# A change to a kernel

A Trainium2 kernel in raw Bass. Each change is traced through the code before it is run; then its result is given, and at the end why.

## The inputs

From the reference program:

~~~python
D_MODEL = 1024
BATCH = 1
SEQ = 512
DEPTH = 2
CHUNK = 64
N_META = 16
Q_BLOCK = 128
HEAD_DIM = 64
DIFF_WIDTH = D_MODEL // 2
FOX_WIDTH = D_MODEL - DIFF_WIDTH
DIFF_HEADS = DIFF_WIDTH // (2 * HEAD_DIM)
FOX_HEADS = FOX_WIDTH // HEAD_DIM
ROT_DIM = HEAD_DIM // 4
ROPE_THETA = 500000.0
RMS_EPS = 1e-6
SUBLN_EPS = 1e-5
COL_SIZES = (DIFF_WIDTH, DIFF_WIDTH, DIFF_WIDTH, DIFF_WIDTH,
             FOX_WIDTH, FOX_WIDTH, FOX_WIDTH, FOX_HEADS, FOX_WIDTH)
D_IN = 4 * DIFF_WIDTH + 4 * FOX_WIDTH + FOX_HEADS
DEPTH_2 = 1
MEM_LEN = 256
NSA_HEADS = 8
NSA_KV_HEADS = 2
NSA_GROUP = NSA_HEADS // NSA_KV_HEADS
SB_HEADS = 8
MIX_WIDTH = (NSA_HEADS + SB_HEADS) * HEAD_DIM
CMP_LEN = 32
CMP_STRIDE = 16
CMP_HIDDEN = 256
SEL_BLOCK = 64
SEL_TOPK = 16
WINDOW = 512
ROT_DIM_2 = HEAD_DIM // 4
MEM_HEADS = 4
D_FF = 2816
NORM_EPS = 1e-6
NEG = -1e30
FORCE_SCORE = 1e4
KV_W = NSA_KV_HEADS * HEAD_DIM
IN_COLS = sum(IN_SPLITS)
_drawn_inputs = setup_inputs
def setup_inputs(seed=0):
    out = dict(first_inputs(seed))
    for name, value in second_inputs(seed + 1).items():
        if name != "x":
            out[name + "_2"] = value
    return out
def setup_inputs(seed=0):
    import zlib
    import numpy as np
    out = dict(_drawn_inputs(seed))
    spreads = {}
    factors = {'forget_bias': 3.593,
     'subln_gain': 5.716,
     'nsa_q_norm_2': 8.0,
     'nsa_kc_norm_2': 8.0,
     'nsa_ks_norm_2': 8.0,
     'nsa_kw_norm_2': 8.0,
     'cmp_pos_k_2': 8.0,
     'cmp_pos_v_2': 3.254,
     'mem_x_norm_2': 8.0,
     'mem_kv_norm_2': 8.0,
     'mem_q_norm_2': 8.0,
     'mem_k_norm_2': 8.0,
     'ffn2_norm_2': 3.24}
    for name, (base, spread) in spreads.items():
        noise = np.random.default_rng([zlib.crc32(name.encode()), seed]).standard_normal(out[name].shape)
        drawn = base * np.exp(spread * noise) if base else spread * noise
        out[name] = __import__('jax').numpy.asarray(drawn.astype(out[name].dtype))
    for name, factor in factors.items():
        out[name] = (out[name] * factor).astype(out[name].dtype)
    return out
~~~

## The kernel

This version passes the check below. Parts that the changes do not touch are left out, as marked.

~~~python
import math
from contextlib import ExitStack
import numpy as np
import concourse.bass as bass
from concourse import mybir
F32 = mybir.dt.float32
F32R = mybir.dt.float32r
I32 = mybir.dt.int32
ALU = mybir.AluOpType
ACT = mybir.ActivationFunctionType
AX = mybir.AxisListType
D = 1024
T = 512
M = 16
L = M + T
KT = 8
FT = 22
NEG = -(2.0 ** 100)
CW = 1056
LN_EXP = "natural_log_exp_and_others"
# ... lines 21 to 26 stand in the diff
    c = []
    for l in range(2):
# ... lines 29 to 35 left out
        c += [(("vb0", l, half), 1024, True) for half in range(2)]
        c += [(("wout", l, k), 1024, True) for k in range(8)]
    def ffn(st):
# ... lines 39 to 44 stand in the diff
    c += [(("kc", 0), 1024, True), (("kc", 1), 1024, True)]
    for k in range(4):
# ... lines 47 to 54 left out
    c += [(("mo", half), 1024, True) for half in range(2)]
    return c + ffn("ffn2")
CHUNKS = chunk_list()
CHUNK = {key: i for i, (key, _, _) in enumerate(CHUNKS)}
# ... lines 59 to 65 stand in the diff
                  ("mean", 128), ("blk", 128), ("rot", 128), ("freq", 1), ("cos", L), ("sin", L),
                  ("strictT", 128), ("tri", 128), ("negone", 128), ("cmpadd", 128), ("cmp01", 128)]:
# ... lines 68 to 87 left out
class Signal:
    counting = True
    def __init__(self, sem):
        self.sem, self.n, self.at = sem, 0, Values()
# ... lines 92 to 100 left out
    def now(self):
        return self.sem, self.n
# ... lines 103 to 108 left out
class Waits:
    def __init__(self, e):
        self.e, self.seen = e, {}
    def wait_ge(self, sem, value):
        if value > self.seen.get(sem, 0):
            self.e.wait_ge(sem, value)
            self.seen[sem] = value
def program(nc, wstream, wpairs, w1, xT, memT, pos, const, param, out):
# ... lines 117 to 120 left out
    with ctx:
        def sem(name):
            return ctx.enter_context(nc.semaphore(name))
        def signal(name):
            return Signal(sem("s_" + name))
        def sb(name, shape, dt=F32, at=None):
            return (at or ctx).enter_context(nc.sbuf_tensor(name, shape, dt))
        tile, rows, sums, rot = signal("tile"), signal("rows"), signal("sums"), signal("rot")
        score, flip, pv, turn, one_mm = signal("score"), signal("flip"), signal("pv"), signal("turn"), signal("one_mm")
        w_hi, x_hi, sq, a_out = signal("w_hi"), signal("x_hi"), signal("sq"), signal("a_out")
        prob, a_flip, a_end, a_one = signal("prob"), signal("a_flip"), signal("a_end"), signal("a_one")
        acc, x_norm, v_lo, v_out, roped = signal("acc"), signal("x_norm"), signal("v_lo"), signal("v_out"), signal("roped")
        peak, v_flip, mixed, v_end, v_one = signal("peak"), signal("v_flip"), signal("mixed"), signal("v_end"), signal("v_one")
        w_lo, x_lo, p_meta, p_one = signal("w_lo"), signal("x_lo"), signal("p_meta"), signal("p_one")
        s_hi, s_lo, w_sum = signal("s_hi"), signal("s_lo"), signal("w_sum")
# ... lines 136 to 142 left out
        d_pair = [sem(f"d_pair{i}") for i in range(9)]
# ... lines 144 to 157 left out
        wh = [sb(f"wh{i}", [128, CW], F32R) for i in range(2)]
        wl = [sb(f"wl{i}", [128, CW], F32R) for i in range(2)]
# ... lines 160 to 176 left out
        PS = ctx.enter_context(nc.psum_tensor("ps", [128, 8 * 512], F32))
        ffn_mem = ExitStack()
        HF = sb("HF", [128, 20 * T], at=ffn_mem)
# ... lines 180 to 185 stand in the diff
        xh1, xl1 = (sb(n, [128, KT, L], F32R, at=swap) for n in ("xh1", "xl1"))
        swap.close()
# ... lines 188 to 266 left out
        def claim(on, b, n, *until):
            for k in range(b, b + n):
                for s in freed[k]:
                    on.wait_ge(*s)
                freed[k] = until
            return PS[:, 512 * b:512 * (b + n)]
        def split_cols(ap, halves, m):
            return ap.rearrange("p (a b) -> p a b", a=halves)[:, :, 0:m]
        def three(ap, halves):
            return ap.rearrange("p (a b) -> p a b", a=halves)
        pair_raw = raw + rawx + [HF[:, 4 * T:6 * T], HF[:, 6 * T:8 * T], xs[:, :, :].rearrange("p a b -> p (a b)")]
        pair_wh, pair_wl = wh + whx, wl + wlx
# ... lines 279 to 285 left out
        HOME = homes()
        HOLDS = {"11": "11", "12": "12", "22": "22", "a": "a", "b": "11", "c": "21", "d": "12"}
        def pair_free(st, u, role):
# ... lines 289 to 291 left out
            return [s_hi[st, u, i], s_lo[st, u, i]] + also
        def slot_was(st, u, s):
            for v in range(u - 1, -1, -1):
                for role, at in HOME[v].items():
# ... lines 296 to 302 stand in the diff
            return [tile[st + "u", PLAIN - 1]] if s < 6 else [s_ for s_ in early_room(st)]
        def early_room(st):
            return [tile["wout", 1, 7]] if st == "ffn1" else [v_out["mo", 7], v_lo["ffn1", "act", 21],
# ... lines 306 to 327 stand in the diff
            number = 0 if st == "ffn1" else PAIRS
            for u in range(PAIRS):
                for j, role in enumerate(QUARTERS):
                    s = HOME[u][role]
                    for s_ in slot_was(st, u, s):
                        on.wait_ge(*s_)
                    e.dma_start(pair_raw[s][:, 0:1024], wpairs[number + u, j]).then_inc(d_pair[s], 16)
        def pair_loaded(st, u, role):
# ... lines 336 to 341 stand in the diff
                    was = PART[CHUNKS[c - 2][0]]
                    on.wait_ge(*w_hi[was])
                    on.wait_ge(*low_part(was))
                for s in raw_handed(c):
                    on.wait_ge(*s)
                n = CHUNKS[c][1]
                src = wstream[offs[c]:offs[c + 1]].rearrange("(p n) -> p n", p=128)
                e.dma_start(raw[c % 2][:, 0:n], src).then_inc(d_raw[c % 2], 16)
# ... lines 350 to 353 left out
        def split_hi(e, on, p):
            if p >= len(PARTS):
                return
            c = CHUNK[PARTS[p]]
            n = CHUNKS[c][1]
            on.wait_ge(d_raw[c % 2], 16 * (c // 2 + 1))
            if p >= 2:
                on.wait_ge(*tile[PARTS[p - 2]])
            for s in half_handed(p):
                on.wait_ge(*s)
            e.activation(wh[p % 2][:, 0:n], raw[c % 2][:, 0:n], ACT.Copy).then_inc(*w_hi(p))
        def split_lo(e, on, p):
            if p >= len(PARTS):
                return
            c = CHUNK[PARTS[p]]
            n = CHUNKS[c][1]
            on.wait_ge(*w_hi[p])
            e.tensor_tensor(wl[p % 2][:, 0:n], raw[c % 2][:, 0:n], wh[p % 2][:, 0:n].bitcast(F32),
                            ALU.subtract).then_inc(*w_lo(p))
        def low_part(p):
            if PARTS[p] in V_SPLIT:
                return s_lo[PARTS[p]]
            return w_lo[p]
        def split_lo_dve(e, on, p):
            c = CHUNK[PARTS[p]]
            on.wait_ge(*w_hi[p])
            e.tensor_tensor(wl[p % 2][:, 0:1024], raw[c % 2][:, 0:1024], wh[p % 2][:, 0:1024].bitcast(F32),
                            ALU.subtract).then_inc(*s_lo(*PARTS[p]))
# ... lines 382 to 385 left out
        def early_tile(e, on, key, o, n, x_hi_of, x_lo_of, src, between=None):
            p = PART[key]
            hh, ll = wh[p % 2], wl[p % 2]
            th, tl = src
            m = n // 2
            on.wait_ge(*w_hi[p])
# ... lines 392 to 402 left out
        def feature_tile(e, on, key, o, n, c0, x, src=None, nk=KT, col=None, last=True, between=None):
            p = PART[key]
            hh, ll = wh[p % 2], wl[p % 2]
# ... lines 406 to 410 left out
            for i in range(halves):
                for k in range(nk):
# ... lines 413 to 415 left out
                    w0 = 128 * k if col is None else 512 * k + 128 * col
# ... lines 417 to 423 left out
        def part_of_tile(e, on, key, o, half, lo, hi, x, c0, src):
            p = PART[key]
            hh, ll = wh[p % 2], wl[p % 2]
# ... lines 427 to 438 left out
        def norm_pe(e, on, st, n, halves, k0, a0, extra=None):
# ... lines 440 to 461 left out
        def turned_scale_pe(e, on, st, firsts, r, of=(0, 2, 4, 6)):
# ... lines 463 to 472 left out
        bank, turns = {}, {}
        def pair(key, of=(0, 2, 4, 6)):
# ... lines 475 to 510 left out
        def swap_rows(e, on, key):
            i, n, made = swap_source(key)
# ... lines 513 to 537 left out
                e.tensor_tensor(KA[:, c, :], u, v, ALU.add).then_inc(*roped(*key, "add", 1))
            else:
                e.tensor_tensor(u, u, v, ALU.add).then_inc(*roped(*key, "add", 1))
# ... lines 541 to 545 left out
        def query_high_act(e, on, key):
            src, to = query_parts(key)
# ... lines 548 to 551 left out
        def query_low_dve(e, on, key):
            kind, l, c = key
            src, to = query_parts(key)
# ... lines 555 to 648 left out
        def token_pe(e, on, v, l, ncols, x, firsts, until, src=None, of=tuple(range(8))):
# ... lines 650 to 906 left out
                self.key, self.lows, self.tile = of.get("key"), of.get("lows"), of.get("tile")
# ... lines 908 to 1500 left out
        def residual_pe(e, on, name, x, n, c0, put, src=None):
# ... lines 1502 to 1516 left out
        def wout_blocks(e, on, l, c, ks, last=False):
# ... lines 1518 to 1587 left out
        def parts_pool(e, on, first, last):
            for q in range(PART[first], PART[last] + 1):
                split_lo(e, on, q + 2)
# ... lines 1591 to 1613 left out
        def hidden(f, lo=0, hi=T):
            if f < 20:
                return HF[:, f * T + lo:f * T + hi]
            return xs[:, :, :].rearrange("p a b -> p (a b)")[:, (f - 20) * T + lo:(f - 20) * T + hi]
        flat = scratch[:, :, :].rearrange("p a b -> p (a b)")
        tflat, xflat = (t[:, :, :].rearrange("p a b -> p (a b)") for t in (tmpn, xb))
        ends, gates_ = flat[:, 0:2048], xflat[:, 0:1024]
        second, fifth = tflat[:, 0:512], tflat[:, 512:1024]
# ... lines 1622 to 1624 left out
        B11, B12, B21, B22 = (normal[:, 4 * i:4 * i + 4, 256 * j:256 * j + 256] for i in range(2) for j in range(2))
# ... lines 1626 to 1632 left out
        def mixed_dve(e, on, st):
            r, _ = token_scale(st)
            def low(i):
# ... lines 1636 to 1671 left out
        def pair_high(e, on, st, q):
# ... lines 1673 to 1677 left out
            e.activation(pair_wh[half_at(st, q)][:, 0:1024], src[:, 0:1024], ACT.Copy).then_inc(*s_hi(st, u, i))
        def pair_low(e, on, st, q):
            u, i = q // 7, q % 7
            on.wait_ge(*pair_ready(st, u, i))
            on.wait_ge(*s_hi[st, u, i])
            src, s = pair_raw[HOME[u][HOLDS[SLOTS[i]]]], half_at(st, q)
            e.tensor_tensor(pair_wl[s][:, 0:1024], src[:, 0:1024], pair_wh[s][:, 0:1024].bitcast(F32),
                            ALU.subtract).then_inc(*s_lo(st, u, i))
        def pair_sum(e, on, st, u, name):
# ... lines 1687 to 1693 left out
            elif name == "c":
                on.wait_ge(*pair_loaded(st, u, "11"))
                on.wait_ge(*w_sum[st, "a", u])
                dst, x, y = of["21"], of["21"], of["11"]
            elif name == "b":
                on.wait_ge(*w_sum[st, "c", u])
                on.wait_ge(*s_hi[st, u, 0])
                on.wait_ge(*s_lo[st, u, 0])
                dst, x, y = of["11"], of["11"], of["a"]
            else:
                on.wait_ge(*w_sum[st, "b", u])
                on.wait_ge(*s_hi[st, u, 2])
                on.wait_ge(*s_lo[st, u, 2])
                dst, x, y = of["12"], of["12"], of["11"]
            e.tensor_tensor(dst, x, y, ALU.add).then_inc(*w_sum(st, name, u))
        def pairs_pe(e, on, st):
            for q in range(7 * PAIRS):
# ... lines 1711 to 1713 left out
                on.wait_ge(*x_hi[st, "x", i])
                on.wait_ge(*v_lo[st, "x", i])
                on.wait_ge(*s_hi[st, u, i])
                on.wait_ge(*s_lo[st, u, i])
                for half in range(2):
                    o = PS[:, 512 * b + 256 * half:512 * b + 256 * half + 256]
                    for k in range(4):
                        w0 = 512 * half + 128 * k
                        r = mm3(e, o, pair_wh[s][:, w0:w0 + 128], pair_wl[s][:, w0:w0 + 128],
                                XSh[:, i, 256 * k:256 * k + 256], XSl[:, i, 256 * k:256 * k + 256], k == 0, k == 3)
                r.then_inc(*tile(st, "pair", u, i))
        def pair_gates(e, on, st, u):
            if u:
                on.wait_ge(*v_out[st, "hidden", u - 1])
# ... lines 1728 to 1731 left out
            e.activation(three(gates_, 4), three(ends, 4)[:, :, 0:256], ACT.Silu).then_inc(*a_out(st, "pair", u))
        def pairs_act(e, on, st):
            n = 7 * PAIRS
            for q in range(n):
                u, i = q // 7, q % 7
                if i == 1:
                    if u:
                        on.wait_ge(*v_out[st, "two", u - 1])
                    on.wait_ge(*tile[st, "pair", u, 0])
                    e.activation(alone, pair_out(u, 0), ACT.Copy).then_inc(*a_out(st, "first", u))
                if q + 3 < n:
                    pair_high(e, on, st, q + 3)
# ... lines 1744 to 1751 stand in the diff
                on.wait_ge(*tile[st, "pair", u, i])
                for s in ready:
# ... lines 1754 to 1759 left out
            def products(u):
                f = PLAIN + 2 * u
                on.wait_ge(*a_out[st, "pair", u])
                e.tensor_tensor(three(hidden(f, 0, 1024), 4), three(gates_, 4), three(ends, 4)[:, :, 256:512],
                                ALU.mult).then_inc(*v_out(st, "hidden", u))
# ... lines 1765 to 1767 left out
            for q in range(n):
# ... lines 1769 to 1788 left out
                if q + 3 < n:
                    pair_low(e, on, st, q + 3)
# ... lines 1791 to 1797 stand in the diff
            j = f % OUTER
            return t[:, j // 2, 512 * (j % 2):512 * (j % 2) + 512]
        def act_made(st, f):
            if f < PLAIN:
                return v_out[st, "gated", f]
            return v_out[st, "hidden", (f - PLAIN) // 2]
        def act_high(e, on, st, f):
            on.wait_ge(*(tile[st, "pair", PAIRS - 1, f // 2] if f < OUTER else tile[st + "k", f - OUTER]))
            on.wait_ge(*act_made(st, f))
            e.activation(act_at(XSh, f), hidden(f), ACT.Copy).then_inc(*x_hi(st, "act", f))
        def act_low(e, on, st, f):
            on.wait_ge(*x_hi[st, "act", f])
            on.wait_ge(*act_made(st, f))
            e.tensor_tensor(act_at(XSl, f), hidden(f), act_at(XSh, f).bitcast(F32), ALU.subtract).then_inc(
                *v_lo(st, "act", f))
        def acts_due(f):
# ... lines 1814 to 1819 stand in the diff
            for f in range(PLAIN):
                ps = claim(on, pair((st, f)), 2, v_out[st, "up", f])
                for s, part in enumerate(("g", "u")):
                    total = None
                    if f == 0 and s == 1 and st == "ffn2":
                        total = lambda: norm_pe(e, on, st, T, 1, pair(st), SUMMED(st))
                    feature_tile(e, on, (st + part, f), three(ps, 2)[:, s:s + 1, :], T, M, normed(st), between=total)
# ... lines 1827 to 1832 stand in the diff
                on.wait_ge(*v_lo[st, "act", f])
                if f < OUTER:
                    p = PART[st + "k", f]
                    on.wait_ge(*w_hi[p])
# ... lines 1837 to 1843 left out
            for m in range(KT):
                p = PART[st + "d", m]
                on.wait_ge(*w_hi[p])
                on.wait_ge(*w_lo[p])
                for f in range(OUTER, FT):
                    w0 = 128 * (f - OUTER)
# ... lines 1850 to 1852 left out
        def ffn_act(e, on, st):
# ... lines 1854 to 1860 left out
            for f in range(PLAIN):
# ... lines 1862 to 1867 left out
                e.activation(xb[:, f % 2, 0:T], xb[:, f % 2, 0:T], ACT.Silu).then_inc(*a_out(st, "silu", f))
                if f + 2 < PLAIN:
                    split_hi(e, on, PART[st + "g", f + 1] + 2)
# ... lines 1871 to 1876 stand in the diff
                split_hi(e, on, PART[st + "k", f] + 2)
                if st == "ffn1" and f == OUTER - 2:
# ... lines 1879 to 1886 left out
        def ffn_dve(e, on, st):
            r, scaled = token_scale(st)
            on.wait_ge(*scaled)
            normal_rows, low, turn_ = mixed_dve(e, on, st)
# ... lines 1891 to 1900 left out
            def product(f):
                on.wait_ge(*v_out[st, "up", f])
                on.wait_ge(*a_out[st, "silu", f])
                e.tensor_tensor(hidden(f), xb[:, f % 2, 0:T], tmpn[:, f % 2, 0:T], ALU.mult).then_inc(
# ... lines 1905 to 1932 left out
            pair_sum(e, on, st, 0, "b")
            pair_low(e, on, st, 2)
# ... lines 1935 to 1940 stand in the diff
                    act_low(e, on, st, g)
                if st == "ffn1":
# ... lines 1943 to 1950 left out
            for m in range(KT):
# ... lines 1952 to 1957 left out
                if st == "ffn1":
                    gained_lo(e, on, "mix", m, h[:, m, M:L], P_("g_mix", m, m + 1), xh[:, m, M:L], xl[:, m, M:L])
                    add_square(e, on, "mix", m, T)
        def ffn_pool(e, on, st):
            if st == "ffn1":
# ... lines 1963 to 1970 stand in the diff
            res, rest = [], v
            for j in range(3):
# ... lines 1973 to 1980 left out
        def rotary_dve(e, on):
            ang, kk_, mm_ = scratch[:, 0, 0:T], scratch[:, 1, 0:T], scratch[:, 3, 0:T]
            count = [0]
            def then(r):
                count[0] += 1
                r.then_inc(*v_one("angle", count[0]))
                on.wait_ge(*v_one.now())
# ... lines 1988 to 1998 left out
            on.wait_ge(*v_one.now())
# ... lines 2000 to 2089 left out
            e.tensor_tensor(u, u, v, ALU.add).then_inc(*roped(*key, "add"))
# ... lines 2091 to 2111 left out
        def hooks_dve(e, on, j, between=None):
# ... lines 2113 to 2359 left out
        ONE_BANK = 7
# ... lines 2361 to 2598 left out
                e.tensor_copy(SPh[:, a % 2, j, 0:n], SPt[:, k % 3, 0:n]).then_inc(*p_one("sb", a, j))
# ... lines 2600 to 2659 left out
            e.tensor_tensor(total, total, late_square(m), ALU.add).then_inc(*acc("ffn2", m))
# ... lines 2661 to 2845 left out
        def gpsimd(e, on):
            e.memset(xm[:, :, :].bitcast(F32), 0.0).then_inc(*p_one("meta rows"))
# ... lines 2848 to 2866 left out
        def load_layer(e, on, l, first):
            for j in range(len(FEATS)):
                stop = CHUNK["dq", l, 0] + j + 4
                load_weights(e, on, first, stop)
                first = stop
                if FEATS[j][0][0] == "d":
                    swap_rows(e, on, (FEATS[j][0], l, FEATS[j][1]))
            for stop, heads in ((CHUNK["va1", l, 0], KEYS[0:2]), (CHUNK["gate", l, 4], KEYS[2:5]),
                                (CHUNK["wout", l, 2], KEYS[5:])):
                load_weights(e, on, first, stop)
                first = max(first, stop)
# ... lines 2878 to 2880 left out
        def sync(e, on):
# ... lines 2882 to 2895 left out
            on.wait_ge(*v_out["ffn1", "hidden", PAIRS - 1])
# ... lines 2897 to 2903 left out
            for t in range(2, 8):
                load_weights(e, on, at, CHUNK["nq", 0] + t + 2)
                at = CHUNK["nq", 0] + t + 2
                load_w1(e, on, t)
            load_weights(e, on, at, CHUNK["wout2", 2])
# ... lines 2909 to 2918 stand in the diff
        count = Counted()
        Signal.counting = True
# ... lines 2921 to 2982 left out
def rows(w):
    return w.reshape(w.shape[0] // 128, 128, w.shape[1]).transpose(1, 0, 2)
# ... lines 2985 to 2991 left out
    at, out = 0, []
# ... lines 2993 to 2996 left out
def weights(a):
    out = []
    for l in range(2):
        dq, dk, dv, dg, fq, fk, fv, ff, fg = pieces_of(a["w_in"][l], (512,) * 7 + (8, 512))
        for d, f in ((dq, fq), (dk, fk)):
            for pair in zip(by_cols(d), by_cols(f)):
                out += pair
        out += by_halves(dv[:, 0:256]) + by_halves(dv[:, 256:512])
        out += by_halves(np.concatenate([fv[:, 256:512], ff], axis=1))
# ... lines 3006 to 3017 stand in the diff
    heads = [m // 2 + 4 * (m % 2) for m in range(8)]
    gt = gt.reshape(D, 8, 3)[:, heads].transpose(0, 2, 1).reshape(D, 24)
    seq = []
    for pair in zip(by_cols(q.reshape(D, 8, 64)[:, heads].reshape(D, 512)), by_cols(qs)):
        seq += pair
    rest = by_cols(ks) + by_cols(kw)
    for c, v in enumerate(([vs, vw], [vv[:, 0:256]], [vv[:, 256:512]])):
        rest += by_halves(np.concatenate(v + [gt[:, 8 * c:8 * c + 8]], axis=1))
    out += by_cols(kc) + by_cols(vc) + seq + rest + by_cols(kk)
    wo = a["w_out_2"][0]
# ... lines 3028 to 3034 stand in the diff
    return np.stack([r[:, j:j + 4].reshape(128, 1024) for r in both for j in range(0, 16, 4)])
def quarters(a):
    out = []
    for st in ("ffn1", "ffn2"):
        gate, up = rows(a[st + "_wg_2"][0]), rows(a[st + "_wu_2"][0])
        for f in range(PLAIN, FT, 2):
            for role in QUARTERS:
# ... lines 3042 to 3048 stand in the diff
        return g.reshape(8, 128).T
# ... lines 3050 to 3067 left out
    return np.concatenate([parts[n] for n in PARAM], axis=1)
# ... lines 3069 to 3091 left out
~~~

## The check

Each version is built for the chip and then run in the instruction-level simulator with its race detector on. The run must end, and the outputs must be finite and agree with the reference within bounds. A version can fail by a data race, a semaphore race, a deadlock, NaN or inf, wrong values, a read of memory that it has not written, or a refusal by the build. The simulator fills memory that was never written with NaN and refuses most reads of bytes that still belong to an earlier tile.

## Change 1, to the kernel above

~~~diff
--- before.py
+++ after.py
@@ -21,6 +21,10 @@
 PLAIN = 4
 PAIRS = (FT - PLAIN) // 2
 OUTER = 14
+QUADS = 6
+DOWN = ([("ffn2a", i) for i in range(QUADS // 2)] + [("ffn2b", j) for j in range(QUADS)] +
+        [("ffn2k", f) for f in range(2 * QUADS, OUTER)] + [("ffn2d", m) for m in range(8)])
+FIRST = {"ffn1": ("ffn1k", 0), "ffn2": DOWN[0]}
 SLOTS = ("11", "a", "12", "b", "c", "d", "22")
 QUARTERS = ("11", "21", "22", "12")
 def chunk_list():
@@ -39,6 +43,8 @@
         r = []
         for f in range(PLAIN):
             r += [((st + "g", f), 1024, True), ((st + "u", f), 1024, True)]
+        if st == "ffn2":
+            return r + [(key, 1024, True) for key in DOWN]
         r += [((st + "k", f), 1024, True) for f in range(OUTER)]
         return r + [((st + "d", m), 1024, True) for m in range(KT)]
     c += ffn("ffn1")
@@ -59,7 +65,7 @@
 PART = {key: i for i, key in enumerate(k for k, _, s in CHUNKS if s)}
 PARTS = list(PART)
 V_SPLIT = {(st + part, f) for st in ("ffn1", "ffn2") for part in "gu" for f in range(2, PLAIN)} | {("wout", l, 2) for l in range(2)}
-V_SPLIT |= {("ffn2u", 0), ("ffn2g", 1)}
+V_SPLIT |= {("ffn2u", 0), ("ffn2g", 1)} | set(DOWN[2:])
 CONST = {}
 _n = 0
 for _name, _w in [("ident", 128), ("causal", 128), ("chunk", 64), ("pick", 8),
@@ -180,6 +186,7 @@
         XSh = sb("XSh", [128, 7, 1024], F32R, at=ffn_mem)
         XSl = sb("XSl", [128, 7, 1024], F32R, at=ffn_mem)
         alone = sb("alone", [128, 512], at=ffn_mem)[:, :]
+        moreh, morel = (sb(n, [128, 2048], F32R, at=ffn_mem) for n in ("moreh", "morel"))
         ffn_mem.close()
         one = ExitStack()
         swap = ExitStack()
@@ -296,7 +303,7 @@
                     if at == s and role != "spare":
                         return pair_free(st, v, role)
             if s < 2:
-                c = CHUNK[st + "k", 0] - 2
+                c = CHUNK[FIRST[st]] - 2
                 c += (c - s) % 2
                 part = PART[CHUNKS[c][0]]
                 return [w_hi[part], low_part(part)]
@@ -306,22 +313,22 @@
                                                               x_hi["ffn1", "act", 21]]
         def raw_handed(c):
             for st in ("ffn1", "ffn2"):
-                if c - CHUNK[st + "k", 0] in (0, 1):
+                if c - CHUNK[FIRST[st]] in (0, 1):
                     return slot_was(st, PAIRS, c % 2)
             return []
         def half_handed(p):
             for st in ("ffn1", "ffn2"):
-                if p - PART[st + "k", 0] in (0, 1):
+                if p - PART[FIRST[st]] in (0, 1):
                     q = max(q for q in range(7 * PAIRS) if half_at(st, q) == p % 2)
                     return [tile[st, "pair", q // 7, q % 7]]
             return []
         def half_at(st, q):
-            return (q + PART[st + "k", 0] % 2) % 4
+            return (q + PART[FIRST[st]] % 2) % 4
         def half_free(st, q):
             if q >= 4:
                 return [tile[st, "pair", (q - 4) // 7, (q - 4) % 7]]
             s = half_at(st, q)
-            p = PART[st + "k", 0] - 2
+            p = PART[FIRST[st]] - 2
             p += (p - s) % 2
             return [tile[PARTS[p]]] if s < 2 else [tile[st + "u", PLAIN - 1]]
         def load_pairs(e, on, st):
@@ -336,6 +343,20 @@
             number = u if st == "ffn1" else PAIRS + u
             s = HOME[u][role]
             return d_pair[s], 16 * (1 + sum(HOME[v % PAIRS][r] == s for v in range(number) for r in QUARTERS))
+        def quad_slot(p, i):
+            return 2 + 2 * (p % 2) + i
+        def load_quad(e, on, p):
+            for i in range(2):
+                s = quad_slot(p, i)
+                for s_ in slot_was("ffn2", PAIRS, s) if p < 2 else [s_lo["ffn2", "quad", p - 2, i],
+                                                                    w_sum["ffn2", "S4", p - 2]]:
+                    on.wait_ge(*s_)
+                n = 2 * p + i
+                e.dma_start(pair_raw[s][:, 0:1024], wpairs[2 * PAIRS + n // 4, n % 4]).then_inc(d_pair[s], 16)
+        def quad_loaded(p, i):
+            s = quad_slot(p, i)
+            before = sum(HOME[v % PAIRS][r] == s for v in range(2 * PAIRS) for r in QUARTERS)
+            return d_pair[s], 16 * (before + p // 2 + 1)
         def load_weights(e, on, first, last):
             for c in range(first, last):
                 if c >= 2:
@@ -1744,8 +1765,11 @@
                 if i == 1 and u:
                     pair_gates(e, on, st, u - 1)
             for f in range(2):
-                split_hi(e, on, PART[st + "k", f])
-                act_high(e, on, st, f)
+                split_hi(e, on, PART[FIRST[st]] + f)
+                if st == "ffn2":
+                    chunk_high(e, on, f)
+                else:
+                    act_high(e, on, st, f)
             pair_gates(e, on, st, PAIRS - 1)
         def pairs_dve(e, on, st, low):
             def add(name, u, dst, i, other, sign, *ready):
@@ -1791,7 +1815,10 @@
                 if u + 1 < PAIRS and i in (3, 5, 6):
                     pair_sum(e, on, st, u + 1, {3: "a", 5: "c", 6: "b"}[i])
             for f in range(2):
-                act_low(e, on, st, f)
+                if st == "ffn2":
+                    chunk_low(e, on, f)
+                else:
+                    act_low(e, on, st, f)
             end21(PAIRS - 1)
             products(PAIRS - 1)
         def act_at(t, f):
@@ -1814,6 +1841,307 @@
             return [g for g in (f + 2, OUTER - 1 + f) if g < FT and (g < OUTER) == (g == f + 2) and f >= (g >= OUTER)]
         def down_bank(m):
             return pair_bank(7 * PAIRS + m)
+        def form_at(t, n):
+            return t[:, 256 * (n % 8):256 * (n % 8) + 256]
+        def block_of(j, i):
+            return HF[:, 1024 * j + 256 * i:1024 * j + 256 * i + 256]
+        def turned_at(j):
+            return flat[:, 1024 + 256 * (j % 4):1280 + 256 * (j % 4)]
+        FORMS = [[("B11", 2 * c), ("B11", 2 * c + 1)] for c in range(QUADS // 2)] + [
+            [("B21", j), ("T4", j)] for j in range(QUADS)]
+        UNITS = {form: i for i, form in enumerate(form for two_ in FORMS for form in two_)}
+        def form_source(form):
+            name, j = form
+            if name == "T4":
+                return turned_at(j), x_norm["ffn2", "T4", j]
+            return block_of(j, 0 if name == "B11" else 2), act_made("ffn2", 2 * j + (name == "B21"))
+        def form_high(e, on, form):
+            src, made = form_source(form)
+            n = UNITS[form]
+            on.wait_ge(*made)
+            if n >= 8:
+                on.wait_ge(*tile[DOWN[(n - 8) // 2]])
+            e.activation(form_at(moreh, n), src, ACT.Copy).then_inc(*x_hi("ffn2", *form))
+        def form_low(e, on, form):
+            src, made = form_source(form)
+            n = UNITS[form]
+            on.wait_ge(*x_hi[("ffn2",) + form])
+            on.wait_ge(*made)
+            e.tensor_tensor(form_at(morel, n), src, form_at(moreh, n).bitcast(F32), ALU.subtract).then_inc(
+                *v_lo("ffn2", *form))
+        def chunk_high(e, on, c):
+            for form in FORMS[c]:
+                form_high(e, on, form)
+        def chunk_low(e, on, c):
+            for form in FORMS[c]:
+                form_low(e, on, form)
+        def late_at(t, f):
+            j = f - 2 * QUADS
+            return t[:, j // 2, 512 * (j % 2):512 * (j % 2) + 512]
+        def late_high(e, on, f):
+            on.wait_ge(*tile["ffn2", "pair", PAIRS - 1, (f - 2 * QUADS) // 2])
+            on.wait_ge(*act_made("ffn2", f))
+            e.activation(late_at(XSh, f), hidden(f), ACT.Copy).then_inc(*x_hi("ffn2", "act", f))
+        def late_low(e, on, f):
+            on.wait_ge(*x_hi["ffn2", "act", f])
+            on.wait_ge(*act_made("ffn2", f))
+            e.tensor_tensor(late_at(XSl, f), hidden(f), late_at(XSh, f).bitcast(F32), ALU.subtract).then_inc(
+                *v_lo("ffn2", "act", f))
+        LATE = {1: (12,), 3: (13,), 5: (14,), 6: (15,), 9: (16, 17, 18), 10: (19, 20, 21)}
+        def quad_forms(p, low):
+            if p in (3, 4):
+                t, a = (morel if low else moreh), 1024 * (p - 3)
+                return t[:, a:a + 1024]
+            return (XSl if low else XSh)[:, {0: 5, 1: 6, 2: 0, 5: 1}[p], :]
+        def quad_forms_free(p):
+            if p < 2:
+                return tile["ffn2", "pair", PAIRS - 1, 5 + p]
+            return tile[{2: ("ffn2k", OUTER - 1), 3: ("ffn2b", QUADS - 1), 4: ("ffn2b", QUADS - 1), 5: ("ffn2d", 7)}[p]]
+        def quad_x_high(e, on, p):
+            on.wait_ge(*x_norm["ffn2", "T2", p])
+            on.wait_ge(*quad_forms_free(p))
+            e.activation(quad_forms(p, False), HF[:, 1024 * p:1024 * p + 1024], ACT.Copy).then_inc(*x_hi("ffn2", "quad", p))
+        def quad_x_low(e, on, p):
+            on.wait_ge(*x_hi["ffn2", "quad", p])
+            e.tensor_tensor(quad_forms(p, True), HF[:, 1024 * p:1024 * p + 1024], quad_forms(p, False).bitcast(F32),
+                            ALU.subtract).then_inc(*v_lo("ffn2", "quad", p))
+        def quad_half(p, i):
+            return 2 + i if p % 2 == 0 else (PART["ffn2d", 6] + i) % 2
+        def quad_half_free(p, i):
+            if p >= 2:
+                return tile["ffn2", "quad", p - 2]
+            if p == 1:
+                return tile["ffn2d", 6 + i]
+            q = max(q for q in range(7 * PAIRS) if half_at("ffn2", q) == 2 + i)
+            return tile["ffn2", "pair", q // 7, q % 7]
+        def quad_raw(p, i):
+            return pair_raw[quad_slot(p, i)][:, 0:1024]
+        def quad_sums(e, on, p):
+            x, y = quad_raw(p, 0), quad_raw(p, 1)
+            on.wait_ge(*quad_loaded(p, 0))
+            on.wait_ge(*quad_loaded(p, 1))
+            e.tensor_tensor(y[:, 512:1024], x[:, 512:1024], y[:, 512:1024], ALU.add).then_inc(*w_sum("ffn2", "S1", p))
+            e.tensor_tensor(x[:, 512:1024], x[:, 0:512], x[:, 512:1024], ALU.subtract).then_inc(*w_sum("ffn2", "S3", p))
+            on.wait_ge(*w_sum["ffn2", "S1", p])
+            e.tensor_tensor(x[:, 0:512], y[:, 512:1024], x[:, 0:512], ALU.subtract).then_inc(*w_sum("ffn2", "S2", p))
+            on.wait_ge(*w_sum["ffn2", "S2", p])
+            e.tensor_tensor(y[:, 0:512], y[:, 0:512], x[:, 0:512], ALU.subtract).then_inc(*w_sum("ffn2", "S4", p))
+        def quad_high(e, on, p):
+            for i in range(2):
+                on.wait_ge(*quad_half_free(p, i))
+                on.wait_ge(*w_sum["ffn2", "S4" if i else "S2", p])
+                e.activation(pair_wh[quad_half(p, i)][:, 0:1024], quad_raw(p, i), ACT.Copy).then_inc(
+                    *s_hi("ffn2", "quad", p, i))
+        def quad_low(e, on, p):
+            for i in range(2):
+                s = quad_half(p, i)
+                on.wait_ge(*s_hi["ffn2", "quad", p, i])
+                e.tensor_tensor(pair_wl[s][:, 0:1024], quad_raw(p, i), pair_wh[s][:, 0:1024].bitcast(F32),
+                                ALU.subtract).then_inc(*s_lo("ffn2", "quad", p, i))
+        def corner(name, m):
+            b = 512 * down_bank(m + 4 * (name in ("21", "22")))
+            a = b + 256 * (name in ("12", "22"))
+            return PS[:, a:a + 256]
+        def corners(name):
+            b = 512 * down_bank(0)
+            return three(PS[:, b:b + 2048], 4)[:, :, 0:256]
+        def mm3_on(e, o, w_h, w_l, x_h, x_l, start):
+            e.matmul(o, w_h, x_h, start=start, stop=False, skip_group_check=True)
+            e.matmul(o, w_h, x_l, start=False, stop=False, skip_group_check=True)
+            return e.matmul(o, w_l, x_h, start=False, stop=True, skip_group_check=True)
+        QUAD_OF = {"M6": (0, 0, 2, "11"), "M7": (0, 512, 1, "21"), "M3": (1, 0, 3, "12"), "M5": (1, 512, 0, "22")}
+        def quad_block(e, on, p, name, m):
+            i, w0, x0, at = QUAD_OF[name]
+            s = quad_half(p, i)
+            on.wait_ge(*s_hi["ffn2", "quad", p, i])
+            on.wait_ge(*s_lo["ffn2", "quad", p, i])
+            on.wait_ge(*v_lo["ffn2", "quad", p])
+            w, x = slice(w0 + 128 * m, w0 + 128 * m + 128), slice(256 * x0, 256 * x0 + 256)
+            return mm3_on(e, corner(at, m), pair_wh[s][:, w], pair_wl[s][:, w], quad_forms(p, False)[:, x],
+                          quad_forms(p, True)[:, x], p == 0 and name != "M6")
+        def down_pe(e, on):
+            st = "ffn2"
+            for c, key in enumerate(DOWN):
+                p = PART[key]
+                hh, ll = wh[p % 2], wl[p % 2]
+                on.wait_ge(*w_hi[p])
+                on.wait_ge(*low_part(p))
+                kind, n = key
+                if kind == "ffn2a":
+                    for i, form in enumerate(FORMS[c]):
+                        on.wait_ge(*v_lo[(st,) + form])
+                        u = UNITS[form]
+                        for m in range(4):
+                            if c == i == 0:
+                                claim(on, down_bank(m), 1, v_out[st, "half", m])
+                            w = slice(512 * i + 128 * m, 512 * i + 128 * m + 128)
+                            r = mm3_on(e, corner("11", m), hh[:, w], ll[:, w], form_at(moreh, u), form_at(morel, u),
+                                       c == i == 0)
+                elif kind == "ffn2b":
+                    for form, at in zip(FORMS[c][::-1], ("21", "11")):
+                        on.wait_ge(*v_lo[(st,) + form])
+                        u = UNITS[form]
+                        if at == "11" and n == 0:
+                            on.wait_ge(*a_out[st, "M1"])
+                        for m in range(4):
+                            d = 128 * m + 512 * (at == "21")
+                            if n == 0 and at == "21":
+                                claim(on, down_bank(m + 4), 1, v_out[st, "half", m + 4])
+                            r = mm3_on(e, corner(at, m), hh[:, d:d + 128], ll[:, d:d + 128], form_at(moreh, u),
+                                       form_at(morel, u), n == 0 and at == "21")
+                elif kind == "ffn2k":
+                    on.wait_ge(*v_lo[st, "act", n])
+                    xh_, xl_ = late_at(XSh, n), late_at(XSl, n)
+                    for m in range(KT):
+                        b, w = 512 * down_bank(m), slice(128 * m, 128 * m + 128)
+                        for a in (0, 256) if n == 2 * QUADS else (0,):
+                            z = 256 if n == 2 * QUADS else 512
+                            r = mm3_on(e, PS[:, b + a:b + a + z], hh[:, w], ll[:, w], xh_[:, a:a + z], xl_[:, a:a + z],
+                                       a > 0)
+                else:
+                    b = 512 * down_bank(n)
+                    for f in range(OUTER, FT):
+                        on.wait_ge(*v_lo[st, "act", f])
+                        w = slice(128 * (f - OUTER), 128 * (f - OUTER) + 128)
+                        r = mm3_on(e, PS[:, b:b + 512], hh[:, w], ll[:, w], late_at(XSh, f), late_at(XSl, f), False)
+                r.then_inc(*tile(*key))
+            on.wait_ge(*a_out[st, "M1 back"])
+            for p in range(QUADS - 2):
+                for name in ("M6", "M3", "M7", "M5"):
+                    for m in range(4):
+                        if p == 0:
+                            on.wait_ge(*v_out[st, "half", m + 4 * (name in ("M7", "M5"))])
+                        r = quad_block(e, on, p, name, m)
+                r.then_inc(*tile(st, "quad", p))
+            for m in (0, 1):
+                for name in QUAD_OF:
+                    quad_block(e, on, QUADS - 2, name, m)
+            for m in range(4):
+                for name in QUAD_OF:
+                    if m > 1:
+                        quad_block(e, on, QUADS - 2, name, m)
+                    quad_block(e, on, QUADS - 1, name, m).then_inc(*tile(st, name, m))
+        def saved(t, m):
+            return t[:, 256 * m:256 * m + 256]
+        halves_ = tflat[:, 0:1024]
+        thirds_ = xflat[:, 0:1024]
+        def down_act(e, on):
+            st, first = "ffn2", PART[DOWN[0]]
+            for c in range(len(DOWN)):
+                if c + 2 < len(FORMS):
+                    form_high(e, on, FORMS[c + 2][0])
+                if c == QUADS // 2 - 1:
+                    on.wait_ge(*tile[DOWN[c]])
+                    e.activation(three(flat[:, 0:1024], 4), corners("11"), ACT.Copy).then_inc(*a_out(st, "M1"))
+                if c + 2 < len(FORMS):
+                    form_high(e, on, FORMS[c + 2][1])
+                for f in LATE.get(c, ()):
+                    late_high(e, on, f)
+                split_hi(e, on, first + c + 2)
+                m = c - len(DOWN) + KT
+                if 0 <= m < QUADS - 1:
+                    quad_x_high(e, on, m)
+                if m == 4:
+                    quad_high(e, on, 0)
+                if m == 5:
+                    for k in range(4):
+                        on.wait_ge(*v_out[st, "half", k])
+                    e.activation(corners("11"), three(flat[:, 0:1024], 4), ACT.Copy).then_inc(*a_out(st, "M1 back"))
+            quad_high(e, on, 1)
+            quad_x_high(e, on, QUADS - 1)
+            for p in range(2, QUADS):
+                quad_high(e, on, p)
+            for m in range(4):
+                on.wait_ge(*tile[st, "M6", m])
+                e.activation(saved(halves_, m), corner("11", m), ACT.Copy, scale=0.5).then_inc(*a_out(st, "U2", m))
+        def down_dve(e, on):
+            st, first = "ffn2", PART[DOWN[0]]
+            def turn_first(j):
+                on.wait_ge(*v_lo[st, "B11", j])
+                on.wait_ge(*act_made(st, 2 * j))
+                e.tensor_tensor(block_of(j, 0), block_of(j, 1), block_of(j, 0), ALU.subtract).then_inc(
+                    *x_norm(st, "T1", j))
+            def turn_fourth(j):
+                on.wait_ge(*act_made(st, 2 * j + 1))
+                if j >= 4:
+                    on.wait_ge(*v_lo[st, "T4", j - 4])
+                e.tensor_tensor(turned_at(j), block_of(j, 2), block_of(j, 3), ALU.subtract).then_inc(
+                    *x_norm(st, "T4 begun", j))
+                on.wait_ge(*x_norm[st, "T1", j])
+                on.wait_ge(*x_norm.now())
+                e.tensor_tensor(turned_at(j), turned_at(j), block_of(j, 0), ALU.add).then_inc(*x_norm(st, "T4", j))
+            def turn_others(j):
+                on.wait_ge(*x_norm[st, "T1", j])
+                on.wait_ge(*v_lo[st, "B21", j])
+                e.tensor_tensor(block_of(j, 1), block_of(j, 3), block_of(j, 1), ALU.subtract).then_inc(
+                    *x_norm(st, "T3", j))
+                e.tensor_tensor(block_of(j, 2), block_of(j, 3), block_of(j, 0), ALU.subtract).then_inc(
+                    *x_norm(st, "T2", j))
+            def half_out(m):
+                b = 512 * down_bank(m)
+                on.wait_ge(*tile["ffn2d", m])
+                e.scalar_tensor_tensor(h[:, m, M:L], PS[:, b:b + 512], 0.5, h[:, m, M:L], ALU.mult, ALU.add).then_inc(
+                    *v_out(st, "half", m))
+            for c in range(len(DOWN)):
+                if c == 0:
+                    turn_first(0)
+                if 1 <= c <= QUADS:
+                    turn_fourth(c - 1)
+                if c + 2 < len(FORMS):
+                    form_low(e, on, FORMS[c + 2][0])
+                if c + 1 < QUADS:
+                    turn_first(c + 1)
+                if c + 2 < len(FORMS):
+                    form_low(e, on, FORMS[c + 2][1])
+                for f in LATE.get(c, ()):
+                    late_low(e, on, f)
+                m = c - len(DOWN) + KT
+                if 0 <= m < QUADS:
+                    turn_others(m)
+                if m >= 1:
+                    half_out(m - 1)
+                if 1 <= m < QUADS:
+                    quad_x_low(e, on, m - 1)
+                if m == 4:
+                    quad_sums(e, on, 0)
+                if m == 6:
+                    quad_low(e, on, 0)
+                    quad_sums(e, on, 1)
+                if c + 2 < len(DOWN):
+                    split_lo_dve(e, on, first + c + 2)
+            half_out(KT - 1)
+            quad_low(e, on, 1)
+            quad_sums(e, on, 2)
+            quad_x_low(e, on, QUADS - 1)
+            for p in range(2, QUADS):
+                quad_low(e, on, p)
+                if p + 1 < QUADS:
+                    quad_sums(e, on, p + 1)
+            def corner_out(name, m):
+                k = m + 4 * (name != "12")
+                a = M + 256 * (name != "21")
+                return h[:, k, a:a + 256]
+            for m in range(4):
+                u, w = saved(halves_, m), saved(thirds_, m)
+                on.wait_ge(*a_out[st, "U2", m])
+                on.wait_ge(*tile[st, "M7", m])
+                e.scalar_tensor_tensor(w, corner("21", m), 0.5, u, ALU.mult, ALU.add).then_inc(*v_out(st, "U3", m))
+                on.wait_ge(*v_out[st, "half", m])
+                e.tensor_tensor(corner_out("12", m), corner_out("12", m), u, ALU.add).then_inc(*v_out(st, "12 U2", m))
+                on.wait_ge(*v_out[st, "U3", m])
+                on.wait_ge(*v_out[st, "half", m + 4])
+                e.tensor_tensor(corner_out("21", m), corner_out("21", m), w, ALU.add)
+                e.tensor_tensor(corner_out("22", m), corner_out("22", m), w, ALU.add).then_inc(*v_out(st, "22 U3", m))
+                on.wait_ge(*tile[st, "M3", m])
+                on.wait_ge(*v_out[st, "12 U2", m])
+                e.scalar_tensor_tensor(corner_out("12", m), corner("12", m), 0.5, corner_out("12", m), ALU.mult,
+                                       ALU.add).then_inc(*v_out(st, "12 M3", m))
+                on.wait_ge(*tile[st, "M5", m])
+                on.wait_ge(*v_out[st, "12 M3", m])
+                e.scalar_tensor_tensor(corner_out("12", m), corner("22", m), 0.5, corner_out("12", m), ALU.mult,
+                                       ALU.add).then_inc(*v_out(st, "d", m))
+                e.scalar_tensor_tensor(corner_out("22", m), corner("22", m), 0.5, corner_out("22", m), ALU.mult,
+                                       ALU.add).then_inc(*v_out(st, "d", m + 4))
         def ffn_pe(e, on, st):
             if st == "ffn2":
                 next_pair(6)
@@ -1827,6 +2155,8 @@
                     if f == 0 and s == 0 and st == "ffn1":
                         final_pe(e, on)
             pairs_pe(e, on, st)
+            if st == "ffn2":
+                return down_pe(e, on)
             outs = {}
             for f in range(FT):
                 on.wait_ge(*x_hi[st, "act", f])
@@ -1871,6 +2201,8 @@
                 for i in ((0, 1), (2, 3, 4), (5, 6), ())[f]:
                     mixed_high(e, on, st, i)
             pairs_act(e, on, st)
+            if st == "ffn2":
+                return down_act(e, on)
             for f in range(OUTER):
                 for g in acts_due(f):
                     act_high(e, on, st, g)
@@ -1935,6 +2267,8 @@
             scaled_out(3)
             product(3)
             pairs_dve(e, on, st, low)
+            if st == "ffn2":
+                return down_dve(e, on)
             angles = rotary_dve(e, on) if st == "ffn1" else iter(())
             for f in range(OUTER):
                 for g in acts_due(f):
@@ -1963,8 +2297,9 @@
                 split_lo(e, on, PART[st + "g", 1])
             split_lo(e, on, PART[st + "u", 1])
             for f in range(2):
-                split_lo(e, on, PART[st + "k", f])
-            parts_pool(e, on, (st + "k", 0), (st + "d", 7))
+                split_lo(e, on, PART[FIRST[st]] + f)
+            if st == "ffn1":
+                parts_pool(e, on, (st + "k", 0), (st + "d", 7))
         TWO_PI = 2.0 * math.pi
         MAGIC = 12582912.0
         def pieces(v):
@@ -2909,10 +3244,15 @@
             on.wait_ge(*pv["sb", 7])
             on.wait_ge(*a_out["sb", "out", 3])
             e.dma_start(hm[:, :, :], memT).then_inc(d_mem, 16)
-            load_weights(e, on, CHUNK["wout2", 2], CHUNK["ffn2k", 0])
+            load_weights(e, on, CHUNK["wout2", 2], CHUNK[FIRST["ffn2"]])
             load_pairs(e, on, "ffn2")
-            load_weights(e, on, CHUNK["ffn2k", 0], len(CHUNKS))
-            for m in range(KT):
+            load_weights(e, on, CHUNK[FIRST["ffn2"]], CHUNK["ffn2d", 2])
+            for p in range(2):
+                load_quad(e, on, p)
+            load_weights(e, on, CHUNK["ffn2d", 2], len(CHUNKS))
+            for p in range(2, QUADS):
+                load_quad(e, on, p)
+            for m in (0, 4, 1, 5, 2, 6, 3, 7):
                 on.wait_ge(*v_out["ffn2", "d", m])
                 e.dma_start(out[:, m, :], h[:, m, M:L]).then_inc(d_out, 16)
             on.wait_ge(d_out, 16 * KT)
@@ -3006,12 +3346,15 @@
         out += by_cols(dg) + by_cols(fg)
         out += by_halves(fv[:, 0:256])
         out += by_cols(a["w_out"][l])
-    def ffn(wg, wu, wd):
+    def ffn(wg, wu, wd, second=False):
         r = []
         for g, u in list(zip(by_cols(wg), by_cols(wu)))[:PLAIN]:
             r += [g, u]
         d = rows(wd)
-        r += [d[:, f].reshape(-1) for f in range(OUTER)]
+        if second:
+            r += [np.concatenate([d[:, 4 * i, 0:512], d[:, 4 * i + 2, 0:512]], axis=1).reshape(-1) for i in range(QUADS // 2)]
+            r += [d[:, 2 * j + 1].reshape(-1) for j in range(QUADS)]
+        r += [d[:, f].reshape(-1) for f in range(2 * QUADS if second else 0, OUTER)]
         return r + [d[:, OUTER:FT, 128 * m:128 * m + 128].reshape(-1) for m in range(8)]
     out += ffn(a["ffn1_wg_2"][0], a["ffn1_wu_2"][0], a["ffn1_wd_2"][0])
     q, kc, vc, ks, vs, kw, vw, gt, qs, kk, vv = pieces_of(a["w_in_2"][0], (512,) + (128,) * 6 + (24, 512, 512, 512))
@@ -3028,7 +3371,7 @@
     out += by_cols(np.concatenate([wo[0:512].reshape(8, 64, D)[heads].reshape(512, D), wo[512:]], axis=0))
     out += by_cols(a["mem_wk_2"][0]) + by_cols(a["mem_wq_2"][0]) + by_halves(a["mem_wv_2"][0])
     out += by_cols(a["mem_wo_2"][0], 512)
-    out += ffn(a["ffn2_wg_2"][0], a["ffn2_wu_2"][0], a["ffn2_wd_2"][0])
+    out += ffn(a["ffn2_wg_2"][0], a["ffn2_wu_2"][0], a["ffn2_wd_2"][0], True)
     return np.concatenate(out)
 def first_layers(a):
     both = [rows(a[name][0]) for name in ("cmp_w1_k_2", "cmp_w1_v_2")]
@@ -3042,7 +3385,9 @@
                 k, c = 4 * (int(role[1]) - 1), 128 * (f + int(role[0]) - 1)
                 both = [w[:, k:k + 4, c:c + 128].reshape(128, 512) for w in (gate, up)]
                 out.append(np.concatenate(both, axis=1))
-    return np.stack(out).reshape(2 * PAIRS, 4, 128, 1024)
+    down = rows(a["ffn2_wd_2"][0])
+    out += [down[:, f] for f in range(2 * QUADS)]
+    return np.stack(out).reshape(2 * PAIRS + QUADS // 2, 4, 128, 1024)
 def params(a):
     parts = {}
     def col(g):
~~~

### Trace

1. Hunks in order.
- Constants: `QUADS = 6`, `DOWN` (3 "a" + 6 "b" + 2 "k" + 8 "d" = 19 chunks), `FIRST`, `V_SPLIT` extended by `DOWN[2:]`.
- `moreh`, `morel`: 2 x 8192 bytes per partition in `ffn_mem`.
- `slot_was`, `raw_handed`, `half_handed`, `half_at`, `half_free` re-based on `FIRST`.
- `load_quad`, `quad_loaded`: raw slots 2 to 5, `d_pair[2..5]`.
- `pairs_act`, `pairs_dve`: the first two chunks take forms instead of acts.
- The new helpers, `down_pe`, `down_act`, `down_dve`: eight down banks cut into corners of 256 columns; `flat`, `tflat`, `xflat`, `HF`, `h`.
- `ffn_pe/act/dve` return early for ffn2, and `ffn_pool` skips `parts_pool` there; sync loads and the output order change; the host packing adds three groups to `wpairs`.

2. Is the host packing in step with the device? "a" chunk i holds `d[:,4i,0:512]` and `d[:,4i+2,0:512]`, matching B11 of 2i and 2i+1, that is f = 4i and 4i+2. "b" chunk j holds row block 2j+1. The `wpairs` groups number 18+3 = 21, and `load_quad` with p=5, i=1 gives n=11, index 20, quarter 3. In bounds.

3. Is the algebra right? With x = W(2p) and y = W(2p+1): A11 = x lo, A21 = x hi, A12 = y lo, A22 = y hi. `quad_sums` makes S1 = A21+A22 in y hi, S3 = A11-A21 in x hi, S2 = S1-A11 in x lo, S4 = A12-S2 in y lo. `turn_*` makes T1 = B12-B11, T3 = B22-B12, T2 = B22-T1, and T4 as B21-B22+T1 = B21-T2. `QUAD_OF` pairs S2 with T2, S3 with T3, S4 with B22 and S1 with T1. That is the Winograd form, with the minus sign of M4 absorbed in T4. In "b", `zip(FORMS[c][::-1], ("21","11"))` puts T4 with A22 into 21 and B21 with A12 into 11. Outputs: C12 = U2+M3+M5, C21 = U3 (its M4 came out through `half_out`), C22 = U3+M5. Correct on paper.

4. Do form slots collide? n=8 reuses slot 0 and waits `tile[DOWN[0]]`, whose chunk used n=0,1. n=17 (last) waits `tile[DOWN[4]]`, which used n=8,9. `form_low` waits on `x_hi`, which came after that wait. Closed.

5. Can the three engines wait in a circle? DVE at c=1 does `turn_fourth(0)`, needing T1 of 0 from c=0; ACT at c=1 wants B21 0 and T4 0. At m=4 ACT's `quad_high(0)` wants S2 and S4 from DVE, which come after `half_out(3)`, needing only `tile["ffn2d", 3]`; its high part was issued earlier. At m=5 ACT waits for halves 0 to 3, already made by DVE at m=4. In the tail p=5 waits `tile quad 3`, which the loop over `range(QUADS - 2)` does signal. No cycle in the printed lines. The homes of slots 2 to 5 are left out.

6. Are late forms safe? Files 12 to 21 sit in XSh slots 0 to 4; quads 0 and 1 use slots 5 and 6; quad 2 uses slot 0 after `("ffn2k", 13)`; quad 5 uses slot 1 after `("ffn2d", 7)`; quads 3 and 4 use `moreh` after the last "b". Each waits on its last reader.

7. Is `flat` shared safely? M1 goes to columns 0:1024, and `turned_at` uses 1024:2048. The previous contents `ends` were read in `products(PAIRS - 1)`; of the columns it reads, `turned_at` first writes 1280:1536, after `turn_fourth(0)` has waited for its own `T4 begun`, which DVE issues after that read, and ACT's M1 copy waits on `tile[DOWN[2]]`, which depends on form lows issued after `products(PAIRS - 1)`. Closed.

8. Now the written bits per bank. Bank m (m = 0..3) has 11 in columns 0:256 and 12 in 256:512. At c=0, i=0, `start` is true: the bank's bits are cleared, and columns 0:256 are set. Chunks "a" and "b" then add into 0:256. The other four banks likewise start at n=0 of "b" in 0:256. So far the sums are right.

9. Chunk ("ffn2k", 12) runs `for a in (0, 256)` with start `a > 0`. At a=0 it adds f=12 to columns 0:256, which already carry f=0..11. At a=256 `e.matmul(o, w_h, x_h, start=start, ...)` has start true on the same bank. Does that clear only its own columns? The Trainium skill's PSUM page says that a first_mm matmul clears the bits of the whole 2 KiB bank on each quadrant written, whatever bytes it writes, and keeps the data. Columns 0:256 keep their data, and their bits become clear.

10. The next write there is chunk ("ffn2k", 13): z=512, a=0, start False. Columns 256:512 have set bits and add. Columns 0:256 have clear bits, so its first matmul overwrites the sum of f=0..12 and sets the bits. This happens in all eight banks, m=0..7. Then `half_out` adds half of a sum that lacks f=0..12 in tokens 0:256. `skip_group_check=True` on these calls names a check being skipped; no printed line restores the bits.

11. The same shape returns in the quads. At p=0, M6 has start False on 11 and adds to M1 put back by ACT (bits set by the 512-wide "d" matmuls). Then M3 at p=0 starts in 256:512 of the same bank and clears the bits of 11. At p=1 M6 overwrites M1 plus the first M6. M5 does the same to M7's corner 21. U2 feeds three of the four corners, so the error spreads to the second token half too.

12. Are bank accesses ordered in the tail? `tile[st, "M6", m]` lets ACT read `corner("11", m)` while PE goes on through M7 to M3, which writes `corner("12", m)` in the same bank with no wait on `a_out U2`. DVE reading `corner("21", m)` against PE's M5 in bank m+4 is alike. The bytes are disjoint, yet the Trainium skill's PSUM page calls two engines in one bank and quadrant a collision. It depends on timing: an M7 block, three or six matmuls of 256 columns, lies between signal and M3. This is a possible B, if the detector works by bank.

13. Does the final `corner_out("21", m)` add without `then_inc` leave the output DMA unordered? It is followed on DVE by four more signalled operations, and `d, m+4` comes last. VectorE's queue is strict FIFO, so this is minor.

14. Space: 16384 bytes are added inside an overlaid stack; the total cannot be formed from the printed lines.

15. Weighing: the bank-wide clear in steps 9 to 11 is met on every schedule, loses thirteen of the twenty-two terms in half the tokens of features 0 to 511, and leaves finite numbers. The bank overlap of step 12 depends on timing or on how the detector counts. The forecast is wrong values, with a bank conflict as the runner-up. What speaks for a pass is only a looser clear than the stated one.

Verdict before the run: it gives wrong values (chance of passing: 25 in 100).

### Result

The version failed with a data race.

~~~text
PsumBankConflict: PSUM bank conflict (core 0): PE WRITE(ps) and the earlier Activation READ(ps) both use PSUM bank 3, partitions 0-31, and nothing orders them: the earlier instruction is Activation instruction #1304 and engine PE is only synchronized with Activation instructions through #1303.
Prior Instruction I-16472 : ACT Activation wait:S[s_tile]>=314 out=[dt.float32@tmpn_set:[[1056, 128], [1, 256]]] in=[dt.float32@ps_set+1536:[[4096, 128], [1, 256]], 0, 0.5, 0] func=ActivationFunctionType.Copy  update:S[s_a_out]++1
Current Instruction I-13309 :  PE Matmult wait:S[s_s_lo]>=167 out=[dt.float32@ps_set+1792:[[4096, 128], [1, 256]]] in=[dt.float32r@XSh_set+1792:[[7168, 128], [1, 256]], dt.float32r@wh0_set:[[1056, 128], [1, 128]]] start_tensor_calc=False stop_tensor_calc=False tile_size=(128, 128) tile_position=(0, 0) 
~~~

## Trying a fix

Step 12 found this. ACT #1304 is U2 at m = 0, reading `corner("11", 0)` at ps_set+1536. PE's M3 of quad 5 writes `corner("12", 0)` at ps_set+1792, the same bank 3, unordered. PE must wait for U2 before M3, and likewise for U3 before M5.

~~~diff
--- before.py
+++ after.py
@@ -2019,4 +2019,8 @@
             for m in range(4):
                 for name in QUAD_OF:
+                    if name == "M3":
+                        on.wait_ge(*a_out[st, "U2", m])
+                    if name == "M5":
+                        on.wait_ge(*v_out[st, "U3", m])
                     if m > 1:
                         quad_block(e, on, QUADS - 2, name, m)
~~~

Both waits stand before the quad 4 block too, so every write of M3 or M5 in this loop follows the read of its bank. U2 needs only M6 and U3 only U2 and M7, all issued earlier, so no circle forms. The larger risk is what the race hid: the bank-wide clear of steps 9 to 11. If the simulator clears written bits by bank, the values come out wrong. Chance of passing: 42 in 100.

The patched version gave wrong values.

~~~text
output 0 (1, 512, 1024): relative error 3.519e-01 (under 2e-2 is asked for); farthest at (0, 162, 862): 7.045733451843262 for -11.430200576782227
~~~

### A second try, on top of the first

The race is gone, and the wrong values it hid now show. Steps 9 to 11 hold: a start clears the written bits of its whole bank. At ("ffn2k", 12) the start on columns 256:512 clears columns 0:256, so ("ffn2k", 13) overwrites f = 0 to 12 there. In quad 0, M3 and M5 clear the bits of 11 and 21, so quad 1 overwrites M6 with M1, and M7. Feature 862, token 162 lies in corner 21. A repair can start each bank once per round, with its first block. In the down round the starts on 11 and 21 leave columns 256:512 clear, so f = 12 needs none. In the quads M6 and M7 must start, and M3 and M5 then overwrite. M1 cannot sit under a starting M6, so it is added from `flat` in SBUF.

~~~diff
--- before.py
+++ after.py
@@ -1959,5 +1959,5 @@
             w, x = slice(w0 + 128 * m, w0 + 128 * m + 128), slice(256 * x0, 256 * x0 + 256)
             return mm3_on(e, corner(at, m), pair_wh[s][:, w], pair_wl[s][:, w], quad_forms(p, False)[:, x],
-                          quad_forms(p, True)[:, x], p == 0 and name != "M6")
+                          quad_forms(p, True)[:, x], p == 0 and name in ("M6", "M7"))
         def down_pe(e, on):
             st = "ffn2"
@@ -1998,5 +1998,5 @@
                             z = 256 if n == 2 * QUADS else 512
                             r = mm3_on(e, PS[:, b + a:b + a + z], hh[:, w], ll[:, w], xh_[:, a:a + z], xl_[:, a:a + z],
-                                       a > 0)
+                                       False)
                 else:
                     b = 512 * down_bank(n)
@@ -2006,5 +2006,4 @@
                         r = mm3_on(e, PS[:, b:b + 512], hh[:, w], ll[:, w], late_at(XSh, f), late_at(XSl, f), False)
                 r.then_inc(*tile(*key))
-            on.wait_ge(*a_out[st, "M1 back"])
             for p in range(QUADS - 2):
                 for name in ("M6", "M3", "M7", "M5"):
@@ -2048,8 +2047,4 @@
                 if m == 4:
                     quad_high(e, on, 0)
-                if m == 5:
-                    for k in range(4):
-                        on.wait_ge(*v_out[st, "half", k])
-                    e.activation(corners("11"), three(flat[:, 0:1024], 4), ACT.Copy).then_inc(*a_out(st, "M1 back"))
             quad_high(e, on, 1)
             quad_x_high(e, on, QUADS - 1)
@@ -2129,4 +2124,6 @@
                 u, w = saved(halves_, m), saved(thirds_, m)
                 on.wait_ge(*a_out[st, "U2", m])
+                e.scalar_tensor_tensor(u, saved(flat, m), 0.5, u, ALU.mult, ALU.add).then_inc(*v_out(st, "U2", m))
+                on.wait_ge(*v_out[st, "U2", m])
                 on.wait_ge(*tile[st, "M7", m])
                 e.scalar_tensor_tensor(w, corner("21", m), 0.5, u, ALU.mult, ALU.add).then_inc(*v_out(st, "U3", m))
~~~

Every bank now gets one start per round, on its first block, and no later start clears a live sum. M6 and M3 still wait for `half` of their bank, so dropping the M1 write-back opens no bank. `turned_at` spares columns 0:1024 of `flat`, and the wait on U2 also covers the earlier M1 copy. The risk is a left-out writer of `flat`, or a further fault in the values; the algebra of step 3 holds on a recount. Chance of passing: 84 in 100.

The patched version passed the check.

The run confirms the two repairs together (not run on a chip). They cure both faults; the M5 wait and each start hunk were not tested alone. PE gives up running ahead of the U2 and U3 reads, and the M1 write-back becomes an addition on DVE. "M6 and M7 must start" is too strong: columns zeroed before quad 0 and blocks without a start would also do.

## Why change 1 failed

The rule, in the message and on the Trainium skill's PSUM page, goes by bank and quadrant; disjoint columns do not help. Before the change ffn2 had no corners and no U2 copy beside PE writes. A TensorE write meeting a ScalarE read raises an error and spoils the read, so a chip is exposed whenever the two overlap (not run). The second fault's rule: a start clears the written bits of its whole bank in the quadrants it writes, so none may fall between two additions to another sum there.

The trace in hindsight. Step 12 found this very pair. Step 15 went wrong: "The bank overlap of step 12 depends on timing or on how the detector counts". Step 12's "It depends on timing" holds for a collision on a chip, not for the check. The detector asks whether a wait orders the pair, and the printed PE lines between `tile(st, "M6", m)` and M3 held none on `a_out` U2. The race was therefore as certain as the value fault. It is also met first, because wrong values show only when the outputs are compared at the end.

Steps 9 to 11 hold: once the race was mended the run gave wrong values, and the patched version, with its starts changed and M1 added in SBUF, passed.

Step 12's second pair, DVE on M7's corner against M5, is real in the code; the message does not name it, and the patched version orders it with a wait on U3. The unsignalled "21" add of step 13 also stands in the patched version, which passed.

To carry over. When two accumulators share a PSUM bank and quadrant, check that the reader of one waits for PE's last write to the whole bank, or that PE waits for the reader. Check too that no start falls in the bank while the other sum must still grow. Where the race detector reports a missing wait between engines, it does so before any wrong value is compared.
